# A change to a kernel

A Trainium2 kernel in raw Bass. Each change is traced through the code before it is run; then its result is given, and at the end why.

## The inputs

From the reference program:

~~~python
D_MODEL = 1024
BATCH = 1
SEQ = 256
DEPTH = 2
MEM_LEN = 256
HEAD_DIM = 64
SELF_WIDTH = 3 * D_MODEL // 4
N_MOBA_HEADS = SELF_WIDTH // HEAD_DIM
N_DIFF_HEADS = SELF_WIDTH // (2 * HEAD_DIM)
N_MEM_HEADS = 4
MEM_WIDTH = N_MEM_HEADS * HEAD_DIM
A_IN = 3 * SELF_WIDTH + MEM_WIDTH
B_IN = SELF_WIDTH + MEM_WIDTH
D_FF = 4 * D_MODEL
MOBA_BLOCK = 256
MOBA_TOPK = 3
Q_BLOCK = 128
MOBA_Q_CHUNK = 32
ROPE_THETA = 10000.0
EPS = 1e-6
NEG = -1e30
N_A_LAYERS = DEPTH // 2
N_B_LAYERS = DEPTH - N_A_LAYERS
DEPTH_2 = 1
CHUNK = 64
MIX_WIDTH = D_MODEL
A_WIDTH = MIX_WIDTH // 2
B_WIDTH = MIX_WIDTH - A_WIDTH
A_HEADS = A_WIDTH // HEAD_DIM
B_HEADS = B_WIDTH // HEAD_DIM
KV_LATENT = 128
IDX_HEADS = 4
IDX_DIM = 32
TOPK_MAX = 256
NUM_BUCKETS = 32
MAX_DISTANCE = 128
ROPE_BASE = 10000.0
RMS_EPS = 1e-6
GN_EPS = 1e-5
FFN_HIDDEN = ((-(-(8 * D_MODEL) // 3) + 255) // 256) * 256
IN_WIDTH = sum(IN_SIZES)
IN_OFFSETS = [int(o) for o in np.cumsum(IN_SIZES)[:-1]]
def setup_inputs(seed=0):
    out = dict(first_inputs(seed))
    for name, value in second_inputs(seed + 1).items():
        if name != "x":
            out[name + "_2"] = value
    return out
def setup_inputs(seed=0):
    import zlib
    import numpy as np
    out = dict(_drawn_inputs(seed))
    spreads = {}
    factors = {'a_lambda': 3.282,
     'a_mem_norm': 8.0,
     'kv_norm': 4.868,
     'b_norm_attn': 8.0,
     'b_mem_norm': 8.0,
     'q_norm_w_2': 8.0,
     'k_norm_w_2': 8.0,
     'kv_norm_w_2': 6.984,
     'rel_bias_2': 5.981,
     'ret_gn_w_2': 7.887,
     'ret_gn_b_2': 6.938,
     'norm2_w_2': 4.229}
    for name, (base, spread) in spreads.items():
        noise = np.random.default_rng([zlib.crc32(name.encode()), seed]).standard_normal(out[name].shape)
        drawn = base * np.exp(spread * noise) if base else spread * noise
        out[name] = __import__('jax').numpy.asarray(drawn.astype(out[name].dtype))
    for name, factor in factors.items():
        out[name] = (out[name] * factor).astype(out[name].dtype)
    return out
~~~

## The kernel

This version passes the check below. Parts that the changes do not touch are left out, as marked.

~~~python
from contextlib import ExitStack
import math
import numpy as np
import concourse.bass as bass
from concourse import mybir
# ... lines 6 to 11 stand in the diff
P = 128
TOK = 256
NT = TOK // P
D = 1024
KT = D // P
DH = 64
COLS = 512
UK = 4
# ... lines 20 to 26 left out
FCHUNK = 256
FCHUNKS = FFN // FCHUNK
EPS = 1e-6
GN_EPS = 1e-5
# ... lines 31 to 39 left out
SCALE = DH ** -0.5
# ... lines 41 to 109 stand in the diff
def shape_tables():
    half = DH // 2
# ... lines 112 to 132 left out
def build(nc, A, out):
# ... lines 134 to 153 left out
    count = Step()
# ... lines 155 to 161 stand in the diff
        st = Step()
        kinds[kind] = kinds.get(kind, -1) + 1
        st.kind, st.name = kind, f"{kind} {kinds[kind]}"
# ... lines 165 to 174 left out
    with ctx:
        def sb(name, shape, dt=F32):
            return ctx.enter_context(nc.sbuf_tensor(name, shape, dt))
        def sem(name):
            return ctx.enter_context(nc.semaphore(name))
# ... lines 180 to 186 left out
        zq = sb("zq", [P, 2, NT, COLS])
        rt = sb("rope_tmp", [P, 2, COLS])
        qk = sb("qk", [P, 24, TOK])
# ... lines 190 to 198 left out
        flip = sb("flip", [P, P])
# ... lines 200 to 204 left out
        wukv = sb("wukv", [P, 2, DH])
        dec = sb("dec", [P, NT, 16])
# ... lines 207 to 216 stand in the diff
        sn = o_nat[:, 1, 0:768].rearrange("p (t b n) -> p t b n", t=2, b=3)
# ... lines 218 to 228 left out
        onehot = e[0:32, 0, :]
        biasvec = e[0:8, 1, :]
        grow = [qk[0:len(group) * KT, 23 - i, 0:P] for i, group in enumerate((GAINS[:FIRST], GAINS[FIRST:]))]
        headq = qk[:, 0:16, :].rearrange("p (b c) n -> p b c n", c=2)
# ... lines 233 to 239 left out
        Pb, Tb, Sb, Ob = ([pair[:, i, :] for i in range(2)] for pair in (Pp, Tp, Sp, Op))
# ... lines 241 to 253 left out
        s_full = sem("s_full")
        nmax_done = sem("nmax_done")
# ... lines 256 to 258 left out
        osq_done = sem("osq_done")
        o_evac = sem("o_evac")
        resid_done = sem("resid_done")
        ss_done = sem("ss_done")
        rstd_done = sem("rstd_done")
# ... lines 264 to 276 left out
        qn_done = sem("qn_done")
        qsq_done = sem("qsq_done")
        decayed = sem("decayed")
        yc_done = sem("yc_done")
# ... lines 281 to 288 stand in the diff
        heads_zeroed = sem("heads_zeroed")
        consts_made = sem("consts_made")
        mem_landed = [sem(f"mem_landed{i}") for i in range(2)]
        x_landed, consts_landed = sem("x_landed"), sem("consts_landed")
# ... lines 293 to 306 left out
        def turn_operand(src, half, gains, ready, set_free, cols=None):
# ... lines 308 to 320 left out
        def multiply(u, lhs, k0, use, bank, start, stop, hold=False, tiles=range(NT)):
# ... lines 322 to 331 left out
        def half_around(action, us, h, lhs, use, bank="P"):
            done = multiply_around(action, us[h], lhs, UK * h, use, bank, h == 0, h == 1)
            split(us[h] + AHEAD)
            return done
        def evacuate(u, pieces, scale, slot_free=None, silu=False, bank="P"):
# ... lines 337 to 343 left out
        def rope_chunk(u, slot, table, scale, slot_free, bank="P"):
# ... lines 345 to 352 left out
        def rope(slot, n, table):
# ... lines 354 to 358 left out
        def turn_heads(src, blocks, pieces, ready):
            use = [t_use(), t_use()]
            for t in range(NT):
                st = add("turn_heads")
                st.t, st.src, st.blocks, st.pieces, st.ready, st.use = t, src, blocks, pieces, ready, use
            return use
# ... lines 365 to 374 stand in the diff
            f = free["S", n % 2]
            free["S", n % 2] = release
# ... lines 377 to 384 left out
        def scores(kind, pair, t, q, k, need):
# ... lines 386 to 401 left out
        def mix(it):
# ... lines 403 to 410 left out
        def attend(it, vneed):
            it.o, it.o_free = o_use()
            it.vneed = vneed
            if it.kind == "diff":
                count.osq += 1
                it.osq = count.osq
# ... lines 417 to 429 stand in the diff
                st = add("residual")
                st.t, st.half, st.bank, st.u, st.scale, st.r = t, half, bank, u, scale, count.resid
# ... lines 432 to 434 left out
        def statistics(src, ready, factor=None, kind="plain"):
            first, st = add("square_sum"), add("statistics")
            st.src, st.ready, st.n, st.ss, st.rs = src, ready, count.rstd, col(2), col(2)
            first.st = st
            st.what, st.factor = kind, factor
            if kind == "final":
# ... lines 441 to 447 stand in the diff
        zfree = [None, None]
# ... lines 449 to 473 left out
        x1 = [half_around(lambda: turn_x(0, "a_norm_attn", 0), memA, 1, 1, m1[1])]
        def mem_pieces(slot):
# ... lines 476 to 482 stand in the diff
            return lambda t: (rope_done, 2 * r + t + 1)
        ev = evacuate(memA[1], mem_pieces(0), rs_mem)
# ... lines 485 to 489 left out
        bias_s = s_use((bias_vec, 1))
        constants = add("constants")
        constants.lam = col(5)
        mkA = turn_heads(zq[:, 0], [0, 1], mem_keys, chunk_ready(ev.chunk))[-1]
        zfree[0] = mkA + 1
# ... lines 495 to 501 stand in the diff
        def mem_item(p, t, qneed, kneed):
            return scores("mem", p, t, 6 + p, mk[:, p, :], max(qneed, kneed))
        def diff_item(h, t):
            return scores("diff", h, t, h, qk[:, 16 + h, :], h_use[h // 2])
        h_use = [turn_heads(zq[:, 1], [0, 1, 2, 3], qk_pieces(0), rope_ready(r0.rope))[-1]]
# ... lines 507 to 513 stand in the diff
        split(v0[0] + AHEAD)
# ... lines 515 to 518 left out
        ev = evacuate(v0[1], [((0, 512), lambda t: v[:, t, 0:512])], rs_x)
# ... lines 520 to 533 left out
        r2 = rope_chunk(qk2[1], 0, rope1, rs_x, zfree[0])
# ... lines 535 to 540 left out
            multiply(memB[h], 1, UK * h, mB[h], "P", h == 0, h == 1, hold=True, tiles=[t])
# ... lines 542 to 561 left out
        ev = evacuate(memB[1], mem_pieces(1), rs_mem, slot_free=zfree[1])
# ... lines 563 to 654 left out
        r1_ = rope(1, 256, rope1)
# ... lines 656 to 662 stand in the diff
        mul_chunk_half(k0, 1, 0, xk, mixed=(m[0], m[1]))
# ... lines 664 to 670 stand in the diff
        attend(m[0], memV); attend(m[1], memV); turn_weights(m[2]); turn_weights(m[3])
# ... lines 672 to 678 left out
        ev = evacuate(kv1[1], [((0, 256), lambda t: zq[:, 0, t, 0:256]), ((256, 512), lambda t: v[:, t, 0:256])],
# ... lines 680 to 690 left out
        ev = evacuate(v1[1], [((0, 512), lambda t: v[:, t, 256:768])], rs_b)
# ... lines 692 to 701 left out
        (uses_a, r), _ = finish_attention(A["b_w_out"][0], c[8:12], o8, q0[1], 1, g_at("b_norm_mlp"), v_all,
                                          lambda: None)
        st = add("late_loads")
        st.o = count.o
# ... lines 706 to 720 left out
        add("normed_statistics").st = rs_2
# ... lines 722 to 728 stand in the diff
        mul_chunk_half(qb, 0, 0, xb, "O")
        INDEX_BLOCK = [8, 10, 9, 11]
# ... lines 731 to 737 stand in the diff
        def index_scores(t):
# ... lines 739 to 747 left out
        def retention_scores(p, after):
# ... lines 749 to 753 left out
        def retention_out(p):
# ... lines 755 to 760 left out
        def select(ix, first, last):
# ... lines 762 to 766 left out
        def tile(us, h, t, use):
            multiply(us[h], 0, UK * h, use[h], "P", h == 0, h == 1, hold=True, tiles=[t])
# ... lines 769 to 775 stand in the diff
        step("shared_key_sum", kava)
# ... lines 777 to 789 left out
        ev = evacuate(vb[1], [((0, 512), lambda t: v[:, t, 0:512])], rs_2)
# ... lines 791 to 805 left out
        select(i1, 0, 4)
# ... lines 807 to 818 stand in the diff
        step("group_sum", group)
# ... lines 820 to 826 stand in the diff
# ... lines 827 to 832 left out
        group.gate = (chunk_evac, 2 * count.chunk)
# ... lines 834 to 842 left out
        multiply(ua, 1, UK, o2, "P", True, False, hold=True, tiles=[0])
# ... lines 844 to 846 left out
        multiply(ua, 1, UK, o2, "P", True, False, hold=True, tiles=[1])
# ... lines 848 to 850 left out
        multiply(ub, 1, UK, o2, "S", True, False, hold=True, tiles=[0])
# ... lines 852 to 855 left out
        multiply(ub, 1, UK, o2, "S", True, False, hold=True, tiles=[1])
# ... lines 857 to 883 left out
        st = add("ffn")
        st.base, st.uset, st.hset, st.t0, st.hi0 = fbase, 1, 0, count.t, count.hi
        st.relu0, st.rs = count.relu2, rs_f
        st.freed = {b: [free[b, t] for t in range(NT)] for b in "PSO"}
        st = add("store")
        st.u, st.rs, st.r = len(UNITS) - 1, rs_f, count.resid
# ... lines 890 to 906 left out
        def _(sp):
# ... lines 908 to 929 left out
            def load_ffn(base):
                with sp.Fori(1, FCHUNKS - 2) as j:
                    for c in range(3):
# ... lines 933 to 936 left out
                        for i in range(2):
# ... lines 938 to 941 left out
                            else:
                                src = A["w_down_2"][0][bass.ds(j * FCHUNK + i * P, P), :]
                                d_ = dst[:, i:i + 1, :]
                            sp.dma_start(d_, src.rearrange("(k p) n -> p k n", p=P)).then_inc(landed[slot[u]], 16)
            def load_gains(group):
                names = (GAINS[:FIRST], GAINS[FIRST:])[group]
                for i, g in enumerate(names):
                    g_ap = A[g] if len(A[g].shape) == 1 else A[g][0]
                    sp.dma_start(grow[group][i * KT:(i + 1) * KT, :], g_ap.rearrange("(k p) -> k p", p=P))\
                      .then_inc(gains_landed[group], 16)
            def load_constants():
                load_gains(1)
                def spread(dst, src):
                    sp.dma_start(dst, src.partition_broadcast(P)).then_inc(consts_landed, 16)
                spread(subln[:], A["a_subln"][0])
                sp.dma_start(rt[:, 0, 0:256], A["a_lambda"][0].rearrange("a d -> (a d)").partition_broadcast(P))\
                   .then_inc(consts_landed, 16)
                spread(kvn[:], A["kv_norm_w_2"][0])
                spread(qkn[:, 0, :], A["q_norm_w_2"][0])
                spread(qkn[:, 1, :], A["k_norm_w_2"][0])
# ... lines 962 to 968 stand in the diff
# ... lines 969 to 975 left out
            while u < N_UNITS:
                if u == 1:
                    load_memory(1)
                if u == 2:
                    sp.dma_start(x[:], A["x"][0].rearrange("(t p) n -> p t n", p=P)).then_inc(x_landed, 16)
# ... lines 981 to 992 left out
            for i, (half, t) in enumerate((c, t) for c in range(2) for t in range(NT)):
                sp.wait_ge(resid_done, last.r + i + 1)
                sp.dma_start(out_rows[:, t, half * COLS:(half + 1) * COLS], x[:, t, half * COLS:(half + 1) * COLS])\
                  .then_inc(stored, 16)
            sp.wait_ge(stored, 16 * 4)
        @block.gpsimd
        def _(pool):
            chain = [0]
            def behind(ins):
# ... lines 1002 to 1032 stand in the diff
                    pool.affine_select(out=tri[:], in_=tri[:], compare_op=ALU.is_ge, fill=0.0, base=0,
                                       pattern=[[1, P]], channel_multiplier=-1).then_inc(consts_made, 1)
                    pool.memset(qk[:, 0:16, :], 0.0).then_inc(heads_zeroed, 1)
                elif st.kind == "constants":
                    pool.wait_ge(bias_vec, 1)
# ... lines 1038 to 1068 stand in the diff
                    pool.wait_ge(gn_landed, 32)
# ... lines 1070 to 1072 left out
                    pool.tensor_tensor(y, y, zq[:, 1, 0, :], ALU.mult).then_inc(ob_done, 1)
        @block.scalar
        def _(act):
            def split_hi(u):
# ... lines 1077 to 1081 left out
                act.activation(shaped(whi, u), shaped(raw, u), ACT.Copy).then_inc(hi_done, 1)
            def split_hi_loop(u, j, j0, per):
                act.wait_ge(landed[slot[u]], j * 32 + (32 * fills[u] - 32 * j0))
                act.wait_ge(mul_done, j * (2 * per) + (2 * prev[u] + 2 - 2 * per * j0))
                act.activation(shaped(whi, u), shaped(raw, u), ACT.Copy).then_inc(hi_done, 1)
# ... lines 1087 to 1130 left out
            for st in program("ACT"):
# ... lines 1132 to 1168 left out
                elif st.kind == "evacuate":
                    t = st.t
                    if t == 0:
                        act.wait_ge(rstd_done, st.scale.n_done)
# ... lines 1173 to 1175 left out
                    for i, ((a, b), dst) in enumerate(st.pieces):
                        ins = act.activation(dst(t), banks[st.bank][t][:, a:b], ACT.Silu if st.silu else ACT.Copy,
                                             scale=st.scale.rs[:, t:t + 1])
                    ins.then_inc(chunk_evac, 1)
                elif st.kind == "turn_heads":
# ... lines 1181 to 1188 stand in the diff
                    act.wait_ge(t_full, it.use + 1)
# ... lines 1190 to 1196 left out
                elif st.kind == "scores":
                    it = st.it
                    act.wait_ge(nmax_done, it.i + 1)
# ... lines 1200 to 1202 left out
                        act.wait_ge(t_full, it.before.use + 1)
# ... lines 1204 to 1210 stand in the diff
                    it = st.it
                    if it.kind == "diff":
                        act.wait_ge(o_full, it.o + 1)
                        if it.osq > 1:
                            act.wait_ge(osq_done, it.osq - 1)
                        act.activation(junk1[:], Ob[it.o % 2][:, 0:P], ACT.Square, accum_out=it.oss).then_inc(osq_done, 1)
                elif st.kind == "late_loads":
                    act.wait_ge(o_evac, st.o)
                    act.dma_start(fgb, A["final_norm"].partition_broadcast(P)).then_inc(late_landed, 16)
# ... lines 1220 to 1223 left out
                elif st.kind == "gain_load":
                    act.wait_ge(t_full, st.free)
                    for i, g in enumerate(("ret_gn_w_2", "ret_gn_b_2")):
                        act.dma_start(gn[:, i, :], A[g][0].partition_broadcast(P)).then_inc(gn_landed, 16)
# ... lines 1228 to 1266 left out
        def _(pe):
# ... lines 1268 to 1374 left out
            for st in program("PE"):
# ... lines 1376 to 1378 left out
                elif st.kind == "constants":
# ... lines 1380 to 1386 stand in the diff
                        wait(st.ready)
# ... lines 1388 to 1442 left out
                elif st.kind == "attend":
# ... lines 1444 to 1448 left out
                    O = Ob[it.o % 2]
# ... lines 1450 to 1527 left out
        def _(dve):
            chain = [0]
            def behind(ins):
                chain[0] += 1
                ins.then_inc(dve_chain, 1)
                dve.wait_ge(dve_chain, chain[0])
            def split_lo(u, hi=None):
                if u >= N_UNITS:
# ... lines 1536 to 1543 stand in the diff
                        dve.wait_ge(up_lo, before * 2 + (st.up0 + q + 1))
# ... lines 1545 to 1588 left out
            def turn_pairs(st, t, nh, src, scale, t1, t2):
# ... lines 1590 to 1594 left out
                for i in range(2):
                    sin = st.table[:, t, 64 + 32 * i:96 + 32 * i].unsqueeze(1).broadcast_to([P, nh, DH // 2])
                    last = dve.scalar_tensor_tensor(out=halves(t2)[:, :, i, :], in0=halves(src)[:, :, 1 - i, :],
# ... lines 1598 to 1625 left out
            for st in program("DVE"):
# ... lines 1627 to 1654 left out
                elif st.kind == "turn_operand":
# ... lines 1656 to 1658 left out
                    for g, s, k0 in st.gains:
                        k = k0 + 2 * b
                        T = Tb[n % 2][:].rearrange("p (k n) -> p k n", k=2)
# ... lines 1662 to 1671 left out
                    rope_from_bank(st)
# ... lines 1673 to 1693 stand in the diff
                    ins = dve.reciprocal(it.rs, it.rs)
# ... lines 1695 to 1702 left out
                elif st.kind == "attend":
                    it = st.it
                    O = Ob[it.o % 2][:, 0:P]
                    at = it.pair * P + (SELF if it.kind == "mem" else 0)
                    dst = o_nat[:, it.t, at:at + P]
                    if it.kind != "diff":
                        dve.wait_ge(o_full, it.o + 1)
                        dve.wait_ge(w_done, it.w)
# ... lines 1711 to 1717 stand in the diff
                                                 op0=ALU.mult, op1=ALU.mult).then_inc(o_evac, 1)
                elif st.kind == "residual":
                    t = st.t
                    if st.scale is not None and t == 0:
                        dve.wait_ge(rstd_done, st.scale.n_done)
# ... lines 1723 to 1736 left out
                elif st.kind == "query_norm":
# ... lines 1738 to 1746 stand in the diff
                elif st.kind == "small_norm":
                    for t in range(NT):
                        dve.wait_ge(chunk_evac, 2 * st.chunk + t + 1)
# ... lines 1750 to 1762 stand in the diff
                elif st.kind == "shared_key_sum":
                    dve.wait_ge(kava_done, 1)
                    for t in range(NT):
# ... lines 1766 to 1775 stand in the diff
                                                           scalar=kv.rs[:, t:t + 1], in1=qkn[:, 0, :],
# ... lines 1777 to 1827 left out
                elif st.kind == "group_center":
                    dve.wait_ge(o_evac, st.o)
                    for t in range(NT):
# ... lines 1831 to 1833 left out
                        dve.tensor_tensor(y, y, spread(mu, DH), ALU.subtract).then_inc(yc_done, 1)
                elif st.kind == "group_sum":
                    group = st.st
# ... lines 1837 to 1846 stand in the diff
# ... lines 1847 to 1852 left out
                elif st.kind == "group_gate":
                    y = o_nat[:, 1, 512:1024]
                    dve.wait_ge(*st.st.gate)
                    dve.tensor_tensor(y, y, zq[:, 1, 1, :], ALU.mult).then_inc(ob_done, 1)
# ... lines 1857 to 1882 left out
~~~

## The check

Each version is built for the chip and then run in the instruction-level simulator with its race detector on. The run must end, and the outputs must be finite and agree with the reference within bounds. A version can fail by a data race, a semaphore race, a deadlock, NaN or inf, wrong values, a read of memory that it has not written, or a refusal by the build. The simulator fills memory that was never written with NaN and refuses most reads of bytes that still belong to an earlier tile.

## Change 1, to the kernel above

~~~diff
--- before.py
+++ after.py
@@ -6,6 +6,7 @@
 F32 = mybir.dt.float32
 F32R = mybir.dt.float32r
 BF16 = mybir.dt.bfloat16
+I32 = mybir.dt.int32
 ACT = mybir.ActivationFunctionType
 ALU = mybir.AluOpType
 AX_X = mybir.AxisListType.X
@@ -41,69 +42,7 @@
 IDX_SCALE = 32 ** -0.5
 IDX_W_SCALE = 4 ** -0.5
 SMALL = 292
-MOVES = {
-    "PE": [
-        ("multiply 78", "turn_operand 42"), ("turn_weights 39", "attend 36"), ("turn_weights 38", "turn_weights 39"),
-        ("scores 39", "multiply 77"), ("turn_weights 37", "attend 34"), ("turn_weights 36", "turn_weights 37"),
-        ("scores 38", "turn_weights 36"), ("scores 36", "multiply 76"), ("scores 34", "turn_weights 33"),
-        ("turn_heads 27", "turn_heads 28"), ("turn_heads 26", "multiply 74"), ("multiply 72", "retention_out 3"),
-        ("multiply 71", "retention_out 2"), ("retention_out 0", "multiply 68"),
-        ("retention_scores 1", "retention_out 0"), ("retention_scores 0", "multiply 67"),
-        ("multiply 66", "retention_scores 0"), ("index_scores 1", "multiply 64"), ("shared_kv 0", "multiply 63"),
-        ("index_scores 0", "shared_kv 0"), ("turn_heads 23", "index_scores 0"), ("turn_heads 22", "turn_heads 23"),
-        ("multiply 62", "turn_heads 22"), ("multiply 47", "attend 30"), ("multiply 46", "turn_weights 30"),
-        ("scores 31", "multiply 46"), ("attend 28", "turn_operand 28"), ("turn_weights 28", "attend 27"),
-        ("scores 30", "attend 26"), ("attend 25", "scores 30"), ("scores 28", "turn_weights 27"),
-        ("turn_weights 25", "attend 22"), ("scores 27", "turn_weights 25"), ("turn_weights 24", "scores 27"),
-        ("scores 26", "multiply 45"), ("attend 21", "scores 26"), ("scores 24", "turn_weights 22"),
-        ("attend 18", "turn_heads 17"), ("turn_weights 18", "attend 17"), ("turn_operand 25", "multiply 34"),
-        ("turn_operand 24", "turn_operand 25"), ("turn_heads 10", "multiply 22"), ("scores 15", "turn_weights 12"),
-        ("scores 14", "scores 15"), ("scores 11", "turn_weights 8"), ("scores 10", "scores 11"),
-        ("multiply 17", "scores 8"), ("attend 6", "turn_heads 6"), ("turn_weights 7", "attend 4"),
-        ("turn_weights 6", "turn_weights 7"), ("turn_weights 5", "attend 2"), ("turn_weights 4", "turn_weights 5"),
-        ("multiply 14", "multiply 15"), ("scores 5", "attend 0"), ("scores 4", "scores 5"),
-        ("scores 3", "turn_weights 0"), ("scores 2", "scores 3"), ("turn_operand 9", "multiply 5"),
-        ("turn_operand 8", "turn_operand 9"), ("multiply 4", "turn_operand 8"), ("multiply 2", "multiply 3"),
-        ("multiply 0", "multiply 1"),
-    ],
-    "DVE": [
-        ("split 54", "attend 36"), ("mix 36", "attend 34"), ("mix 35", "mix 36"), ("attend 33", "scores 37"),
-        ("split 53", "attend 33"), ("scores 35", "scores 36"), ("scores 34", "mix 32"),
-        ("group_scale 0", "scores 33"), ("select 15", "scores 32"), ("select 14", "select 15"),
-        ("select 13", "select 14"), ("select 12", "select 13"), ("select 11", "select 12"),
-        ("group_sum 0", "query_scale 0"), ("retention_out 2", "retention_out 3"),
-        ("retention_scores 3", "retention_out 2"), ("split 52", "query_norm 0"), ("retention_out 1", "split 52"),
-        ("retention_scores 2", "retention_out 1"), ("retention_out 0", "retention_scores 2"),
-        ("shared_key_norm 0", "select 7"), ("retention_scores 1", "select 6"), ("split 49", "split 50"),
-        ("retention_scores 0", "split 49"), ("rope_chunk 13", "split 47"), ("rope_chunk 12", "rope_chunk 13"),
-        ("index_sum 0", "rope_chunk 12"), ("statistics 5", "split 43"), ("split 35", "mix 30"),
-        ("split 34", "split 35"), ("attend 29", "split 34"), ("attend 28", "attend 29"), ("scores 30", "mix 28"),
-        ("turn_operand 29", "scores 30"), ("turn_operand 28", "turn_operand 29"), ("attend 25", "attend 26"),
-        ("scores 29", "mix 26"), ("scores 28", "scores 29"), ("attend 22", "mix 25"), ("scores 27", "attend 22"),
-        ("scores 26", "scores 27"), ("split 33", "scores 26"), ("split 32", "split 33"), ("scores 25", "attend 21"),
-        ("attend 19", "attend 20"), ("scores 24", "mix 22"), ("split 31", "scores 20"), ("split 30", "split 31"),
-        ("turn_operand 14", "split 17"), ("turn_operand 15", "turn_operand 14"), ("split 16", "diff_norm 5"),
-        ("split 15", "split 16"), ("mix 14", "diff_norm 3"), ("attend 7", "mix 11"), ("attend 6", "mix 8"),
-        ("mix 7", "attend 6"), ("split 13", "diff_norm 1"), ("split 12", "split 13"), ("split 9", "split 10"),
-        ("mix 4", "split 9"), ("scores 5", "mix 4"), ("scores 4", "scores 5"), ("split 4", "split 5"),
-        ("split 2", "split 3"),
-    ],
-    "ACT": [
-        ("scores 35", "split 54"), ("split 53", "scores 35"), ("evacuate 21", "scores 32"),
-        ("evacuate 20", "evacuate 21"), ("gain_load 0", "turn_heads 28"), ("turn_heads 27", "gain_load 0"),
-        ("bias_load 0", "turn_heads 27"), ("turn_heads 26", "bias_load 0"), ("split 52", "evacuate 18"),
-        ("index_scores 1", "split 49"), ("statistics 5", "turn_operand 38"), ("square_sum 5", "statistics 5"),
-        ("split 38", "turn_operand 32"), ("split 37", "split 38"), ("split 34", "scores 30"),
-        ("turn_operand 29", "split 34"), ("turn_operand 28", "turn_operand 29"), ("scores 28", "turn_weights 27"),
-        ("scores 27", "turn_weights 25"), ("scores 26", "turn_weights 24"), ("split 33", "evacuate 12"),
-        ("turn_weights 22", "split 33"), ("turn_weights 23", "turn_weights 22"), ("split 25", "turn_operand 22"),
-        ("split 24", "split 25"), ("turn_heads 11", "turn_operand 14"), ("evacuate 7", "attend 14"),
-        ("scores 14", "turn_weights 13"), ("scores 10", "turn_weights 9"), ("scores 7", "attend 2"),
-        ("scores 6", "scores 7"), ("turn_weights 5", "scores 6"), ("split 13", "turn_weights 5"),
-        ("scores 4", "split 10"), ("turn_operand 9", "split 5"), ("turn_operand 8", "turn_operand 9"),
-        ("turn_operand 7", "split 4"), ("turn_operand 6", "turn_operand 7"), ("split 2", "split 3"),
-    ],
-}
+MOVES = {}
 GAINS = ["a_mem_norm", "b_mem_norm", "a_norm_attn", "a_norm_mlp", "kv_norm", "b_norm_attn",
          "b_norm_mlp", "norm1_w_2", "final_norm", "norm2_w_2"]
 FIRST = 3
@@ -155,7 +94,7 @@
     count.t, count.hi, count.chunk, count.s, count.o, count.resid = 0, 0, 0, 0, 0, 0
     count.rstd, count.rope, count.exp, count.relu2, count.osq, count.ss = 0, 0, 0, 0, 0, 0
     count.decayed, count.w, count.dots, count.rope_read = 0, 0, 0, 0
-    count.up, count.inverse, count.sums = 0, 0, 0
+    count.up = 0
     free = {}
     kinds = {}
     def add(kind):
@@ -207,10 +146,9 @@
         selmask = sb("selmask", [P, NT, TOK], BF16)
         stat = sb("stat", [P, STATS])
         newton = sb("newton", [P, 2, 16])
-        minus_half = sb("minus_half", [P, 16])
         junk1 = sb("junk1", [P, P], BF16)
-        rel8 = sb("rel8", [32, 8])
         mem_nat = o_nat
+        rel8 = rt[0:32, 1, 0:8]
         hidden = zq[:, 0, :, :]
         crosses, squares = ([zq[:, s, q, :].rearrange("p (b n) -> p b n", b=2) for q in range(2)] for s in range(2))
         zs = o_nat[:, 0, 0:2 * SMALL].rearrange("p (t n) -> p t n", t=2)
@@ -281,8 +219,6 @@
         ysq_done = sem("ysq_done")
         yn_done = sem("yn_done")
         ob_done = sem("ob_done")
-        sum_done = sem("sum_done")
-        inverse_done = sem("inverse_done")
         x_normed = sem("x_normed")
         dve_chain = sem("dve_chain")
         pool_chain = sem("pool_chain")
@@ -365,10 +301,10 @@
         LOW, HIGH, ALL = slice(0, DH), slice(DH, P), slice(0, P)
         tok = lambda t: slice(t * P, (t + 1) * P)
         def pairs(a, first, n):
-            return [(ALL, slice(a, a + n), lambda t: qk[:, first:first + n, tok(t)])]
-        def heads(a, first, n):
-            return [(LOW, slice(a, a + n), lambda t: headq[LOW, first:first + n, 0, tok(t)]),
-                    (HIGH, slice(a, a + n), lambda t: headq[HIGH, first:first + n, 1, tok(t)])]
+            return [(ALL, slice(a, a + n), lambda t: qk[:, first:first + n, tok(t)], 1.0)]
+        def heads(a, first, n, scale=1.0):
+            return [(LOW, slice(a, a + n), lambda t: headq[LOW, first:first + n, 0, tok(t)], scale),
+                    (HIGH, slice(a, a + n), lambda t: headq[HIGH, first:first + n, 1, tok(t)], scale)]
         def s_use(release):
             n = count.s
             count.s += 1
@@ -417,13 +353,8 @@
             st = add("attend")
             st.it = it
             return it.o + 1
-        def inverse_use(st, summed=True):
-            count.inverse += 1
-            count.sums += summed
-            st.inverse, st.sum = count.inverse, count.sums
         def norm(pair):
             st = add("diff_norm")
-            inverse_use(st, False)
             st.items, (st.oss, st.ors) = pair, pair[0].both
         def residual(half, bank, u, scale):
             for t in range(NT):
@@ -441,7 +372,7 @@
                 st.ss2, st.r2 = col(2), col(2)
             st.sums = count.ss + 1
             count.ss += 3 if kind == "final" else 2
-            count.rstd += 2 if kind == "final" else 1
+            count.rstd += 1
             st.n_done = count.rstd
             return st
         g_at = lambda name: GAINS.index(name) * KT
@@ -476,7 +407,7 @@
             return [((0, 256), lambda t: zq[:, slot, t, 0:256]),
                     ((256, 512), lambda t: memkv[:, 1, t * 256:t * 256 + 256])]
         mk = memkv[:, 0, :].rearrange("p (b n) -> p b n", b=2)
-        mem_keys = [(ALL, slice(0, 2), lambda t: mk[:, :, tok(t)])]
+        mem_keys = [(ALL, slice(0, 2), lambda t: mk[:, :, tok(t)], 1.0)]
         def chunk_ready(ch):
             return lambda t: (chunk_evac, 2 * ch + t + 1)
         def rope_ready(r):
@@ -495,7 +426,7 @@
         add("lambda").lam = constants.lam
         r0 = rope_chunk(qk0[1], 1, rope1, rs_x, None, "O")
         mB.append(half_around(lambda: turn_mem("b_mem_norm", 1, 2 * memA[1] + 2), vm, 0, 0, x1[0]))
-        qk_pieces = lambda a: heads(0, a, 2) + pairs(2, 16 + a, 2)
+        qk_pieces = lambda a: heads(0, a, 2, SCALE) + pairs(2, 16 + a, 2)
         mul_chunk_half(vm, 1, 0, x1)
         ev = evacuate(vm[1], [((0, 256), lambda t: v[:, t, 512:768]), ((256, 512), lambda t: zq[:, 0, t, 0:256])],
                       rs_x, slot_free=zfree[0])
@@ -507,7 +438,7 @@
         zfree[1] = h_use[0] + 1
         multiply(v0[0], 0, 0, x1[0], "P", True, False, hold=True, tiles=[0])
         d = [diff_item(0, 0), diff_item(0, 1)]
-        qm_use = turn_heads(zq[:, 0], [0, 1], heads(0, 6, 2), chunk_ready(ev.chunk))[-1]
+        qm_use = turn_heads(zq[:, 0], [0, 1], heads(0, 6, 2, SCALE), chunk_ready(ev.chunk))[-1]
         zfree[0] = qm_use + 1
         multiply(v0[0], 0, 0, x1[0], "P", True, False, hold=True, tiles=[1])
         mix(d[0]); mix(d[1])
@@ -656,7 +587,7 @@
         turn_kv = lambda h: turn_operand(x, h, [(g_at("kv_norm"), 0, UK * h)], (resid_done, r1.r + 2), 2 * last + 2)[-1]
         xk = [half_around(lambda: turn_kv(h), q0, h, 1, xb[h], "O") for h in range(2)]
         r0_ = rope_chunk(q0[1], 0, rope1, rs_b, zfree[0], "O")
-        qm_use = half_around(lambda: turn_heads(zq[:, 1], [0, 1, 2, 3], heads(0, 4, 4), rope_ready(r1_.rope))[-1],
+        qm_use = half_around(lambda: turn_heads(zq[:, 1], [0, 1, 2, 3], heads(0, 4, 4, SCALE), rope_ready(r1_.rope))[-1],
                              k0, 0, 0, xk[0])
         zfree[1] = qm_use + 1
         m = [mem_item(0, 0, qm_use, mkB), mem_item(0, 1, qm_use, mkB)]
@@ -664,7 +595,7 @@
         r2_ = rope_chunk(k0[1], 1, rope1, rs_b, zfree[1])
         turn_weights(m[0]); turn_weights(m[1])
         m += [mem_item(1, 0, qm_use, mkB), mem_item(1, 1, qm_use, mkB)]
-        q_use = turn_heads(zq[:, 0], [0, 1, 2, 3], heads(0, 0, 4), rope_ready(r0_.rope))[-1]
+        q_use = turn_heads(zq[:, 0], [0, 1, 2, 3], heads(0, 0, 4, SCALE), rope_ready(r0_.rope))[-1]
         zfree[0] = q_use + 1
         memV = (chunk_evac, 2 * memB_chunk + 2)
         mul_chunk_half(kv1, 0, 0, xk, mixed=(m[2], m[3]))
@@ -722,7 +653,6 @@
         mul_chunk_half(sm, 1, 0, xb)
         ev = evacuate(sm[1], [((0, SMALL), lambda t: zs[:, t, :])], rs_2)
         small = add("small_norm")
-        inverse_use(small)
         small.chunk, small.ss, small.rs = ev.chunk, col(2), col(2)
         mul_chunk_half(kb, 1, 0, xb, "S")
         rk = rope_chunk(kb[1], 1, rope2, rs_2, zfree[1], "S")
@@ -731,7 +661,7 @@
         index_q = lambda h: (lambda t: qk[32 * h:32 * h + 32, INDEX_BLOCK[h]:INDEX_BLOCK[h] + 1, tok(t)])
         def turn_small():
             return turn_heads(sn[:, :, :, :].rearrange("p t b n -> p t (b n)"), [0, 1, 2],
-                              [(slice(32 * h, 32 * h + 32), slice(0, 1), index_q(h)) for h in range(4)] +
+                              [(slice(32 * h, 32 * h + 32), slice(0, 1), index_q(h), 1.0) for h in range(4)] +
                               pairs(1, Q_IK, 2), lambda t: (sn_done, t + 1))[-1]
         sn_use = half_around(turn_small, qb, 1, 0, xb[1], "O")
         rq = rope_chunk(qb[1], 0, rope2, rs_2, zfree[0], "O")
@@ -769,7 +699,6 @@
         tile(vb, 0, 0, xb)
         i0 = index_scores(0)
         kava = add("shared_kv")
-        inverse_use(kava)
         kava.use, kava.s, kava.ss, kava.rs = sn_use, s_use((kava_done, 1)), col(2), col(2)
         va_need = (kava_done, 1)
         step("index_sum", i0)
@@ -807,12 +736,10 @@
         tile(qa, 1, 1, xb)
         ev = evacuate(qa[1], [((0, 512), lambda t: zq[:, 0, t, :])], rs_2, slot_free=zfree[0])
         qn = add("query_norm")
-        inverse_use(qn)
         qn.chunk, qn.ss, qn.rs = ev.chunk, col(16), col(16)
         split(qa[1] + AHEAD)
         last = retention_out(3)
         group = add("group_center")
-        inverse_use(group)
         group.o, group.mu, group.va, group.rs = last[1], col(16), col(16), col(16)
         step("query_scale", qn)
         tile(gb, 0, 0, xb)
@@ -820,7 +747,7 @@
         tile(gb, 0, 1, xb)
         split(gb[0] + AHEAD)
         tile(gb, 1, 0, xb)
-        qa_use = turn_heads(zq[:, 0], [0, 1, 2, 3], heads(0, 0, 4), lambda t: (qn_done, t + 1))[-1]
+        qa_use = turn_heads(zq[:, 0], [0, 1, 2, 3], heads(0, 0, 4, SCALE), lambda t: (qn_done, t + 1))[-1]
         zfree[0] = qa_use + 1
         st = add("gain_load")
         st.free = zfree[0]
@@ -962,7 +889,7 @@
                 for dst, name in ((rope1, "rope1"), (rope2, "rope2"), (dec, "decays")):
                     sp.dma_start(dst[:], A[name].rearrange("(t p) n -> p t n", p=P)).then_inc(consts_landed, 16)
                 sp.dma_start(onehot, A["bucket_onehot"]).then_inc(consts_landed, 16)
-                sp.dma_start(rel8[:], A["rel_bias_2"]).then_inc(consts_landed, 16)
+                sp.dma_start(rel8, A["rel_bias_2"]).then_inc(consts_landed, 16)
                 sp.dma_start(wukv[:, 0, :], A["w_uk_2"][0]).then_inc(consts_landed, 16)
                 sp.dma_start(wukv[:, 1, :], A["w_uv_2"][0]).then_inc(consts_landed, 16)
             mlps = {st.base: st.w for st in STEPS if st.kind == "mlp"}
@@ -1002,31 +929,18 @@
                 chain[0] += 1
                 ins.then_inc(pool_chain, 1)
                 pool.wait_ge(pool_chain, chain[0])
-            def inverse_rms(dst, ss, n, eps=EPS):
-                width = dst.shape[1]
-                var, r2 = newton[:, 0, 0:width], newton[:, 1, 0:width]
-                behind(pool.tensor_scalar(var, ss, 1.0 / n, eps, ALU.mult, ALU.add))
-                behind(pool.tensor_tensor(dst, var, minus_half[:, 0:width], ALU.pow))
-                behind(pool.tensor_tensor(r2, dst, dst, ALU.mult))
-                behind(pool.tensor_tensor(r2, r2, var, ALU.mult))
-                behind(pool.tensor_scalar(r2, r2, -0.5, 1.5, ALU.mult, ALU.add))
-                return pool.tensor_tensor(dst, dst, r2, ALU.mult)
-            def inverse_of_sums(st, dst, ss, n, eps=EPS):
-                pool.wait_ge(sum_done, st.sum)
-                inverse_rms(dst, ss, n, eps).then_inc(inverse_done, 1)
             for st in program("POOL"):
                 if st.kind == "setup":
                     behind(pool.memset(ident[:], 0.0))
                     pool.affine_select(out=ident[:], in_=ident[:], compare_op=ALU.not_equal, fill=1.0, base=0,
                                        pattern=[[-1, P]], channel_multiplier=1).then_inc(consts_made, 1)
-                    pool.memset(minus_half[:], -0.5)
                     pool.memset(tri[:], 1.0)
                     pool.memset(flip[:], 0.0)
                     pool.memset(identb[:], 0.0)
                     behind(pool.memset(cmask[:], 0.0))
                     pool.affine_select(out=identb[:], in_=identb[:], compare_op=ALU.not_equal, fill=1.0, base=0,
                                        pattern=[[-1, P]], channel_multiplier=1).then_inc(consts_made, 1)
-                    pool.affine_select(out=flip[:], in_=flip[:], compare_op=ALU.not_equal, fill=1.0 / SCALE,
+                    pool.affine_select(out=flip[:], in_=flip[:], compare_op=ALU.not_equal, fill=1.0,
                                        base=1 - P, pattern=[[1, P]], channel_multiplier=1).then_inc(consts_made, 1)
                     pool.affine_select(out=cmask[:], in_=cmask[:], compare_op=ALU.is_ge, fill=NEG, base=0,
                                        pattern=[[-1, P]], channel_multiplier=1).then_inc(consts_made, 1)
@@ -1038,31 +952,9 @@
                     pool.dma_start(bias_dram, biasvec).then_inc(bias_stored, 16)
                 elif st.kind == "lambda":
                     pool.wait_ge(lam_done, 1)
-                elif st.kind == "statistics":
-                    pool.wait_ge(ss_done, st.sums + 1)
-                    ins = inverse_rms(st.rs, st.ss, D)
-                    if st.what == "square":
-                        behind(ins)
-                        ins = pool.tensor_tensor(st.rs, st.rs, st.rs, ALU.mult)
-                    ins.then_inc(rstd_done, 1)
-                    if st.what == "final":
-                        pool.wait_ge(ss_done, st.sums + 2)
-                        behind(inverse_rms(st.r2, st.ss2, D))
-                        pool.tensor_tensor(st.rs, st.rs, st.r2, ALU.mult).then_inc(rstd_done, 1)
-                elif st.kind == "diff_norm":
-                    pool.wait_ge(osq_done, st.items[1].osq)
-                    inverse_rms(st.ors, st.oss, P).then_inc(inverse_done, 1)
                 elif st.kind == "late_loads":
                     pool.wait_ge(o_evac, st.o)
                     pool.memset(qk[:, 0:16, :], 0.0).then_inc(heads_zeroed, 1)
-                elif st.kind == "query_norm":
-                    inverse_of_sums(st, st.rs, st.ss, DH)
-                elif st.kind == "small_norm":
-                    inverse_of_sums(st, st.rs, st.ss, P)
-                elif st.kind == "shared_key_sum":
-                    inverse_of_sums(st.st, st.st.rs, st.st.ss, DH)
-                elif st.kind == "group_sum":
-                    inverse_of_sums(st.st, st.st.rs, st.st.va, DH, GN_EPS)
                 elif st.kind == "group_gate":
                     y = o_nat[:, 0, 512:1024]
                     pool.wait_ge(yn_done, 1)
@@ -1181,8 +1073,8 @@
                     n = st.use[st.t]
                     act.wait_ge(t_full, n + 1)
                     T = Tb[n % 2][:].rearrange("p (b n) -> p b n", b=4)
-                    for ps, bs, dst in st.pieces:
-                        ins = act.activation(dst(st.t), T[ps, bs, :], ACT.Copy)
+                    for ps, bs, dst, scale in st.pieces:
+                        ins = act.activation(dst(st.t), T[ps, bs, :], ACT.Copy, scale=scale)
                     ins.then_inc(t_evac[n % 2], 1)
                 elif st.kind == "turn_weights":
                     it = st.it
@@ -1204,7 +1096,7 @@
                     for c in range(2):
                         dst = e[:, it.buf, c * it.n:(c + 1) * it.n]
                         src = Sb[it.s % 2][:, c * it.n:(c + 1) * it.n]
-                        ins = act.activation(dst, src, ACT.Exp, bias=it.nm[:, c:c + 1], scale=SCALE,
+                        ins = act.activation(dst, src, ACT.Exp, bias=it.nm[:, c:c + 1],
                                              accum_out=it.rs[:, c:c + 1])
                     ins.then_inc(exp_done, 1)
                 elif st.kind == "attend":
@@ -1380,7 +1272,7 @@
                     pe.wait_ge(consts_made, 5)
                     turn_gains(1)
                     pe.wait_ge(consts_landed, CONSTS)
-                    pe.matmul(Sb[bias_s[0] % 2][0:8, :], rel8[:], onehot, start=True, stop=True).then_inc(s_full, 1)
+                    pe.matmul(Sb[bias_s[0] % 2][0:8, :], rel8, onehot, start=True, stop=True).then_inc(s_full, 1)
                 elif st.kind == "turn_operand":
                     n = st.use[st.b]
                     if st.b == 0:
@@ -1536,8 +1428,20 @@
                     return
                 dve.wait_ge(hi_done, u + 1 if hi is None else hi)
                 dve.tensor_tensor(shaped(wlo, u), shaped(raw, u), shaped(whi, u), ALU.subtract).then_inc(lo_done, 1)
-            def wait_inverse(st):
-                dve.wait_ge(inverse_done, st.inverse)
+            def inverse_rms(dst, ss, n, eps=EPS):
+                width = dst.shape[1]
+                var, r2 = newton[:, 0, 0:width], newton[:, 1, 0:width]
+                behind(dve.tensor_scalar(var, ss, 1.0 / n, eps, ALU.mult, ALU.add))
+                bits, half = dst.bitcast(I32), r2.bitcast(I32)
+                behind(dve.tensor_scalar(half, var.bitcast(I32), 1, None, ALU.logical_shift_right))
+                behind(dve.tensor_scalar(bits, half, -1.0, float(0x5f3759df), ALU.mult, ALU.add))
+                for i in range(3):
+                    behind(dve.tensor_tensor(r2, dst, dst, ALU.mult))
+                    behind(dve.scalar_tensor_tensor(out=r2, in0=r2, scalar=-0.5, in1=var, op0=ALU.mult, op1=ALU.mult))
+                    ins = dve.scalar_tensor_tensor(out=dst, in0=r2, scalar=1.5, in1=dst, op0=ALU.add, op1=ALU.mult)
+                    if i < 2:
+                        behind(ins)
+                return ins
             def square_relu(st, j, pairs, before=None):
                 for q, pair in enumerate(pairs):
                     if before is not None:
@@ -1673,21 +1577,31 @@
                 elif st.kind == "rope":
                     rope_in_place(st)
                 elif st.kind == "statistics":
-                    if st.what == "final":
+                    dve.wait_ge(ss_done, st.sums + 1)
+                    ins = inverse_rms(st.rs, st.ss, D)
+                    if st.what == "square":
+                        behind(ins)
+                        ins = dve.tensor_tensor(st.rs, st.rs, st.rs, ALU.mult)
+                    if st.what != "final":
+                        ins.then_inc(rstd_done, 1)
+                    else:
+                        behind(ins)
                         dve.wait_ge(late_landed, 16)
                         dve.wait_ge(t_full, st.factor)
-                        dve.wait_ge(rstd_done, st.n + 1)
                         for t in range(NT):
                             ins = dve.scalar_tensor_tensor(out=x[:, t, :], in0=x[:, t, :], scalar=st.rs[:, t:t + 1],
                                                            in1=fgb, op0=ALU.mult, op1=ALU.mult)
                         ins.then_inc(x_normed, 1)
+                elif st.kind == "normed_statistics":
+                    final = st.st
+                    dve.wait_ge(ss_done, final.sums + 2)
+                    behind(inverse_rms(final.r2, final.ss2, D))
+                    dve.tensor_tensor(final.rs, final.rs, final.r2, ALU.mult).then_inc(rstd_done, 1)
                 elif st.kind == "scores":
                     it = st.it
                     dve.wait_ge(s_full, it.s + 1)
                     S = Sb[it.s % 2][:, 0:2 * it.n].rearrange("p (c n) -> p c n", c=2)
-                    behind(dve.tensor_reduce(it.nm, S, AX_X, ALU.max))
-                    dve.tensor_scalar(it.nm, it.nm, -SCALE, None, ALU.mult)\
-                       .then_inc(nmax_done, 1)
+                    dve.tensor_reduce(it.nm, S, AX_X, ALU.max, negate=True).then_inc(nmax_done, 1)
                 elif st.kind == "mix":
                     it = st.it
                     dve.wait_ge(exp_done, it.exp + 1)
@@ -1711,7 +1625,8 @@
                         dve.tensor_tensor(heads_view(dst, 2), heads_view(O, 2), spread(it.rs, DH), ALU.mult)\
                            .then_inc(o_evac, 1)
                 elif st.kind == "diff_norm":
-                    wait_inverse(st)
+                    dve.wait_ge(osq_done, st.items[1].osq)
+                    behind(inverse_rms(st.ors, st.oss, P))
                     for it in st.items:
                         dve.scalar_tensor_tensor(out=o_nat[:, it.t, it.pair * P:(it.pair + 1) * P],
                                                  in0=Ob[it.o % 2][:, 0:P], scalar=it.ors, in1=subln[:],
@@ -1738,9 +1653,9 @@
                     for t in range(NT):
                         dve.wait_ge(qsq_done, t + 1)
                         ins = dve.tensor_reduce(st.ss[:, 8 * t:8 * t + 8], heads_view(query_sq[:, t, :]), AX_X, ALU.add)
-                    ins.then_inc(sum_done, 1)
+                    behind(ins)
+                    behind(inverse_rms(st.rs, st.ss, DH))
                 elif st.kind == "query_scale":
-                    wait_inverse(st.st)
                     for t in range(NT):
                         z = heads_view(zq[:, 0, t, :])
                         dve.tensor_tensor(z, z, spread(st.st.rs[:, 8 * t:8 * t + 8], DH), ALU.mult).then_inc(qn_done, 1)
@@ -1750,13 +1665,13 @@
                         c = zs[:, t, 0:P]
                         ins = dve.tensor_tensor_reduce(sn[:, t, 2, :], c, c, 1.0, 0.0, ALU.mult, ALU.add,
                                                        st.ss[:, t:t + 1])
-                    ins.then_inc(sum_done, 1)
+                    behind(ins)
+                    behind(inverse_rms(st.rs, st.ss, P))
                     for t in range(NT):
                         z = zs[:, t, :]
                         dve.tensor_copy(sn[:, t, 0, :], z[:, P:2 * P])
                         dve.tensor_copy(sn[:, t, 1, :].rearrange("p (r d) -> p r d", r=4),
                                         z[:, 2 * P:2 * P + 32].unsqueeze(1).broadcast_to([P, 4, 32]))
-                    wait_inverse(st)
                     for t in range(NT):
                         dve.scalar_tensor_tensor(out=sn[:, t, 2, :], in0=zs[:, t, 0:P], scalar=st.rs[:, t:t + 1],
                                                  in1=kvn[:], op0=ALU.mult, op1=ALU.mult).then_inc(sn_done, 1)
@@ -1766,10 +1681,10 @@
                         ka = sn[:, t, 1, 0:DH]
                         ins = dve.tensor_tensor_reduce(sn[:, t, 2, 0:DH], ka, ka, 1.0, 0.0, ALU.mult, ALU.add,
                                                        st.st.ss[:, t:t + 1])
-                    ins.then_inc(sum_done, 1)
+                    behind(ins)
+                    behind(inverse_rms(st.st.rs, st.st.ss, DH))
                 elif st.kind == "shared_key_norm":
                     kv = st.st
-                    wait_inverse(kv)
                     for t in range(NT):
                         for c in range(2):
                             ins = dve.scalar_tensor_tensor(out=sn[:, t, 0, c * DH:(c + 1) * DH], in0=sn[:, t, 1, 0:DH],
@@ -1837,10 +1752,10 @@
                     for t in range(NT):
                         dve.wait_ge(ysq_done, t + 1)
                         ins = dve.tensor_reduce(group.va[:, 8 * t:8 * t + 8], heads_view(rt[:, t, :]), AX_X, ALU.add)
-                    ins.then_inc(sum_done, 1)
+                    behind(ins)
+                    behind(inverse_rms(group.rs, group.va, DH, GN_EPS))
                 elif st.kind == "group_scale":
                     group = st.st
-                    wait_inverse(group)
                     for t in range(NT):
                         y = heads_view(o_nat[:, t, 512:1024])
                         dve.tensor_tensor(y, y, spread(group.rs[:, 8 * t:8 * t + 8], DH), ALU.mult).then_inc(yn_done, 1)
~~~

### Trace

1. The diff, hunk by hunk.
 - `I32` is added. `MOVES` becomes empty, so all engines follow plain step order.
 - `count.inverse` and `count.sums` go.
 - `minus_half` goes; `rel8` becomes `rt[0:32, 1, 0:8]`.
 - Semaphores `sum_done` and `inverse_done` go.
 - Pieces of `turn_heads` get a fourth member, a scale.
 - `inverse_use` and its five calls go.
 - `count.rstd` grows by 1 for "final" too.
 - Query pieces carry `SCALE`; the others carry 1.0.
 - The constants DMA and bias matmul use the new `rel8`.
 - Pool loses its inverse code, and the `flip` fill becomes 1.0.
 - ACT applies the piece scale; `Exp` loses `scale=SCALE`.
 - DVE gets `inverse_rms` and a `normed_statistics` branch; the score maximum is negated in the reduction.

2. Removed waits against removed increments. `sum_done` was raised by query_norm, small_norm, shared_key_sum and group_sum, and waited on in Pool's `inverse_of_sums`; both ends go. `inverse_done` was raised on Pool and waited on through `wait_inverse`. The calls in diff_norm, query_scale, small_norm, shared_key_norm and group_scale are all deleted. `inverse_use` disappears with its calls, and no printed line reads `st.inverse` or `st.sum`.

3. `rstd_done` counts. A plain statistics step sets `n_done = count.rstd` after adding 1, and DVE raises it once: first step 1, second step 2. "final" formerly added 2, from two Pool increments. Now the final branch of `statistics` raises nothing, and `normed_statistics` raises once through `dve.tensor_tensor(final.rs, final.rs, final.r2, ALU.mult).then_inc(rstd_done, 1)`. Only one increment exists for that step, and `n_done` is one higher than before it. Counts agree. The deleted `rstd_done, st.n + 1` wait is replaced by `behind(ins)` on the same engine.

4. `ss_done` for "final". `st.sums = count.ss + 1`, and three increments are reserved. With count.ss = c, the first wait is c+2 and the second c+3. DVE waits c+2, computes `rs`, scales x and raises `x_normed`. The third square sum comes from ACT (lines left out). DVE then waits c+3 in a later step, added by `add("normed_statistics").st = rs_2`. Could this close a cycle? DVE supplies `x_normed` before waiting for c+3, so the printed part of the chain moves forward.

5. Arithmetic of the new inverse. `var = ss/n + eps`. The shift goes to `half`, the int32 view of `r2`, and is exact in raw-bit mode. Then `bits = half * -1.0 + 0x5f3759df` runs in fp32, since the Trainium skill says integers are exact only below 2^24. For var = 1.0 the bits are 0x3f800000, half 0x1fc00000, and the result is near 0x3f7759df, about 0.966. Rounding loses some low bits of a seed only. Each pass computes y², then -0.5·y²·var, then (r2+1.5)·y. A seed error of about 3.4 percent falls to about 0.0018, then about 5e-6, then fp32 rounding. The formula is right, for positive var.

6. Hazards inside it on DVE. The skill warns that a same-engine read-after-write is not safe without a wait. Every instruction but the last of pass 2 is wrapped in `behind`, which increments `dve_chain` and waits for the running count; the counter is the engine's own. The returned instruction is wrapped by diff_norm, query_norm, small_norm, shared_key_sum and group_sum. Plain statistics attaches `rstd_done`, on which printed consumers (evacuate, residual) wait; "square" wraps before squaring. The sums: `behind(ins)` follows the second reduction, and the first precedes it in the strict DVE queue. `newton` has one writer now, and a later call's first write to `r2` comes after its own `behind` on `var`. Width reaches 16, and `newton` has 16.

7. Is the source of diff_norm ready? `dve.wait_ge(osq_done, st.items[1].osq)` precedes the inverse, and ACT raises `osq_done` in attend, an earlier step. The scaled value `it.ors` is read after `behind`. The old Pool code used the same wait, so no producer is lost.

8. Score scaling. Formerly exp(SCALE·S - SCALE·max); now S is built from queries already multiplied by SCALE = 0.125, an exact power of two, and the bias is -max through `negate=True`. Which queries? `qk_pieces` scales heads and leaves the `pairs` keys at 1.0; qm in both layers, q_use, and qa_use carry SCALE. `mem_keys` and the index pieces carry 1.0. Would the bias disagree? It passed through `flip` filled with 1/SCALE to cancel the exponent's scale; the fill 1.0 matches the new unscaled exponent. Masks stay hugely negative. Left-out `heads` calls keep the default 1.0; whether any is a softmax query does not show.

9. Tuple arity. ACT unpacks `for ps, bs, dst, scale in st.pieces`. Every printed producer (`pairs`, `heads`, `mem_keys`, the index list) has four members. A custom three-member list in left-out lines is not visible.

10. Aliasing `rel8`. The DMA writes `rt[0:32, 1, 0:8]`, beside the lambda bytes `rt[:, 0, 0:256]`, which are disjoint. PE reads it after `pe.wait_ge(consts_landed, CONSTS)`; the number of DMAs is unchanged. The operand is F32 at partition 0, 32 rows by 8, the former shape. Who writes `rt` slot 1 later? `rope_tmp` serves rope. The first rope is r0, recorded after "constants" and "lambda", reading bank O, which a PE multiply must fill. If that multiply follows constants in PE order, PE's in-order completion puts the bias matmul before the rope write. The lines of that multiply and the lambda scratch are left out, so this is the thinnest place.

11. Pool setup. `consts_made` counted ident, identb, flip, cmask and tri: 5, and PE waits for 5. The removed `minus_half` memset had no increment. `behind` on cmask still covers the earlier memsets. Pool's lambda, late_loads and group_gate branches keep waits raised elsewhere.

12. Empty `MOVES`. Could step order deadlock? Each step is recorded after what supplies it: scores before mix, mix before turn_weights, attend before diff_norm, group_center before group_sum before group_scale. query_norm on DVE waits for ACT squares of the same step, fed by an earlier evacuation. The moves only interleaved these per engine. Plain order keeps producers ahead in the printed steps; split calls are issued with the `AHEAD` offset. The hidden waits in multiply limit the certainty.

13. Other operand checks. `tensor_reduce` reads one PSUM input and writes SBUF stat columns; `bitcast(I32)` keeps the 4-byte size; ACT takes an immediate scale. SBUF use falls.

14. Weighing. No printed line gives a lost producer, a wrong count or a wrong scale. The riskiest new access is PE's read of `rel8` inside `rt`, guarded at its start by the `consts_landed` wait and at its end by r0 coming after "constants". A data race there is the main alternative, then a deadlock from the plain order. The forecast is a pass.

Verdict before the run: it passes the check (chance of passing: 77 in 100).

### Result

The version passed the check.

## Why change 1 passed

A near version deadlocked:

~~~text
DeadlockException: Deadlock detected!
simulate(): machine quiescent with 17 timeline(s) still parked — deadlock:
  core 0 I-1440: parked on SemWait { wait: SyncWait { sync_type: semaphore, id: 123, ant_name: Some("rstd_done"), wait_mode: sem_ge_imm, wait_value: Some(7), wait_reg: None }, receive_overhead_ns: 4 }
  core 0 I-408: parked on SemWait { wait: SyncWait { sync_type: semaphore, id: 104, ant_name: Some("hi_done"), wait_mode: sem_ge_imm, wait_value: Some(103), wait_reg: None }, receive_overhead_ns: 0 }
[cut]
~~~

From that version to this one (the hunks that bear on the fault; 8 others are left out):

~~~diff
--- before.py
+++ after.py
@@ -373,5 +373,5 @@
             st.sums = count.ss + 1
             count.ss += 3 if kind == "final" else 2
-            count.rstd += 2 if kind == "final" else 1
+            count.rstd += 1
             st.n_done = count.rstd
             return st
~~~

The easiest place to break is the `rstd_done` count for the "final" statistics step. The old Pool code raised it twice there: once after the first inverse, and once after `pool.tensor_tensor(st.rs, st.rs, st.r2, ALU.mult)`. The new DVE code raises nothing in the "final" branch of `statistics`. Its single increment is `dve.tensor_tensor(final.rs, final.rs, final.r2, ALU.mult).then_inc(rstd_done, 1)` in `normed_statistics`. The line that keeps this right is `count.rstd += 1`.

The near version kept `count.rstd += 2 if kind == "final" else 1` while also raising once for that step. From there on, `n_done` stood one above the number of increments made up to and including that step. Its message shows this: I-1440 is parked on `rstd_done` >= 7, which likely stood at 6. The `hi_done` wait of I-408 is likely a consequence.

The deciding rule comes from the code: a `wait_ge` value must not exceed what the increments that can come before that wait has passed add up to. An increment from a later step that itself depends on the wait cannot make up the shortfall.

Within the inverse, `behind` orders each same-engine read-after-write, which a skill page says needs a wait. At diff_norm and the other direct readers, `behind(inverse_rms(...))` orders the last write too.

The trace in hindsight. The forecast was right. Step 3 decided it: one increment in `normed_statistics` against one added to `count.rstd`, with the removed `st.n + 1` wait replaced by `behind(ins)`. This is the very count that the near version had wrong.

Steps 8, 9, 10 and 12 rested partly on left-out lines: other `heads` callers, other piece lists, the multiply ahead of r0, and the hidden waits under plain order. The pass settles these for the simulator: no unpacking error, no reported race on `rel8` inside `rt`, no deadlock from the empty `MOVES`, and values within bounds. A run on a chip was not run.

To carry over. When a semaphore's increments move to another engine and their number per step changes, recount the increments left on every branch against the bookkeeping that produces the wait values, here `count.rstd` and `n_done` for the "final" step.
